# Weight splitting in the MLP up-projection: low part of every second 1024-column piece formed by an accumulating DMA

A Trainium2 kernel in Tile, reviewed for correctness before it was run.

## The reference

~~~python
import jax, jax.numpy as jnp
from jax import lax
import numpy as np
D_MODEL = 2048
BATCH = 1
SEQ = 256
DEPTH = 2
D_A = D_MODEL // 2
CONF_KERNEL = 31
D_B = D_MODEL // 2
FNET_GROUPS = 8
FNET_GROUP_CH = D_B // FNET_GROUPS
IN_EVEN = 2 * D_A + D_B
MIX_EVEN = D_A + D_B
D_C = D_MODEL // 2
SHORT_KERNEL = 3
MLA_HEADS = 8
Q_LORA = 512
KV_LORA = 256
QK_NOPE = 128
QK_ROPE = 64
V_HEAD = 128
QK_HEAD = QK_NOPE + QK_ROPE
D_ATT = MLA_HEADS * V_HEAD
IN_ODD = 3 * D_C + Q_LORA + KV_LORA + QK_ROPE
MIX_ODD = D_C + D_ATT
ROPE_THETA = 10000.0
Q_BLOCK = 128
D_FF = 4 * D_MODEL
EPS = 1e-6
kernel_name = "hybrid_conformer_fnet_shortconv_mla_encoder"
def rmsnorm(x, g):
    xf = x.astype(jnp.float32)
    y = xf * lax.rsqrt(jnp.mean(xf * xf, axis=-1, keepdims=True) + EPS)
    return (y * g.astype(jnp.float32)).astype(x.dtype)
def layernorm(x, g, b):
    xf = x.astype(jnp.float32)
    mu = jnp.mean(xf, axis=-1, keepdims=True)
    var = jnp.mean(jnp.square(xf - mu), axis=-1, keepdims=True)
    y = (xf - mu) * lax.rsqrt(var + EPS)
    return (y * g.astype(jnp.float32) + b.astype(jnp.float32)).astype(x.dtype)
def dwconv(x, w):
    k, c = w.shape
    pad = k // 2
    return lax.conv_general_dilated(
        x, w[:, None, :].astype(x.dtype), window_strides=(1,),
        padding=[(pad, pad)], dimension_numbers=("NWC", "WIO", "NWC"),
        feature_group_count=c)
def conformer_conv(u, conv_w, conv_b, ln_g, ln_b):
    val, gate = u[..., :D_A], u[..., D_A:]
    h = val * jax.nn.sigmoid(gate)
    h = dwconv(h, conv_w) + conv_b.astype(h.dtype)
    h = layernorm(h, ln_g, ln_b)
    return jax.nn.silu(h)
def fourier_mix(u):
    b, s, _ = u.shape
    z = u.astype(jnp.float32).reshape(b, s, FNET_GROUPS, FNET_GROUP_CH)
    f = jnp.fft.fftn(z, axes=(1, 3), norm="ortho")
    return jnp.real(f).reshape(b, s, D_B).astype(u.dtype)
def short_gated_conv(u, conv_w):
    b_gate = u[..., :D_C]
    c_gate = u[..., D_C:2 * D_C]
    h = u[..., 2 * D_C:]
    return b_gate * dwconv(c_gate * h, conv_w)
def rope_tables(seq):
    inv = 1.0 / (ROPE_THETA ** (jnp.arange(0, QK_ROPE, 2, dtype=jnp.float32) / QK_ROPE))
    ang = jnp.arange(seq, dtype=jnp.float32)[:, None] * inv[None, :]
    return jnp.cos(ang), jnp.sin(ang)
def apply_rope(x, cos, sin):
    half = x.shape[-1] // 2
    x1, x2 = x[..., :half], x[..., half:]
    cos = cos.astype(x.dtype)
    sin = sin.astype(x.dtype)
    return jnp.concatenate([x1 * cos - x2 * sin, x1 * sin + x2 * cos], axis=-1)
def mla(u, q_norm_g, w_uq, kv_norm_g, w_ukv, cos, sin):
    b, s, _ = u.shape
    c_q = u[..., :Q_LORA]
    c_kv = u[..., Q_LORA:Q_LORA + KV_LORA]
    k_r = u[..., Q_LORA + KV_LORA:]
    q = jnp.einsum('bsr,re->bse', rmsnorm(c_q, q_norm_g), w_uq)
    q = q.reshape(b, s, MLA_HEADS, QK_HEAD)
    q = jnp.concatenate([q[..., :QK_NOPE],
                         apply_rope(q[..., QK_NOPE:], cos[None, :, None, :], sin[None, :, None, :])], axis=-1)
    kv = jnp.einsum('bsr,re->bse', rmsnorm(c_kv, kv_norm_g), w_ukv)
    kv = kv.reshape(b, s, MLA_HEADS, QK_NOPE + V_HEAD)
    k_nope, v = kv[..., :QK_NOPE], kv[..., QK_NOPE:]
    k_r = apply_rope(k_r, cos[None], sin[None])
    k = jnp.concatenate([k_nope, jnp.broadcast_to(k_r[:, :, None, :], (b, s, MLA_HEADS, QK_ROPE))], axis=-1)
    scale = QK_HEAD ** -0.5
    nblk = s // Q_BLOCK
    qb = q.reshape(b, nblk, Q_BLOCK, MLA_HEADS, QK_HEAD).transpose(1, 0, 2, 3, 4)
    def attend(qblk):
        sc = jnp.einsum('bqhd,bkhd->bhqk', qblk, k).astype(jnp.float32) * scale
        p = jax.nn.softmax(sc, axis=-1).astype(v.dtype)
        return jnp.einsum('bhqk,bkhd->bqhd', p, v)
    o = lax.map(attend, qb)
    return o.transpose(1, 0, 2, 3, 4).reshape(b, s, D_ATT)
def sq_relu_mlp(h, w_up, w_down):
    a = jnp.einsum('bsd,df->bsf', h, w_up)
    a = jnp.square(jax.nn.relu(a))
    return jnp.einsum('bsf,fd->bsd', a, w_down)
def setup_inputs(seed: int = 0) -> dict:
    key = jax.random.key(seed)
    ks = iter(jax.random.split(key, 32))
    n_even = (DEPTH + 1) // 2
    n_odd = DEPTH // 2
    def w(shape, fan_in):
        return jax.random.normal(next(ks), shape, jnp.float32) * (fan_in ** -0.5)
    def gain(shape):
        return 1.0 + 0.01 * jax.random.normal(next(ks), shape, jnp.float32)
    def bias(shape):
        return 0.02 * jax.random.normal(next(ks), shape, jnp.float32)
    return {
        "x": jax.random.normal(next(ks), (BATCH, SEQ, D_MODEL), jnp.float32),
        "mix_norm_e": gain((n_even, D_MODEL)),
        "w_in_e": w((n_even, D_MODEL, IN_EVEN), D_MODEL),
        "conv_a_w": w((n_even, CONF_KERNEL, D_A), CONF_KERNEL),
        "conv_a_b": bias((n_even, D_A)),
        "ln_a_g": gain((n_even, D_A)),
        "ln_a_b": bias((n_even, D_A)),
        "w_out_e": w((n_even, MIX_EVEN, D_MODEL), MIX_EVEN),
        "mix_norm_o": gain((n_odd, D_MODEL)),
        "w_in_o": w((n_odd, D_MODEL, IN_ODD), D_MODEL),
        "conv_c_w": w((n_odd, SHORT_KERNEL, D_C), SHORT_KERNEL),
        "q_norm_g": gain((n_odd, Q_LORA)),
        "w_uq": w((n_odd, Q_LORA, MLA_HEADS * QK_HEAD), Q_LORA),
        "kv_norm_g": gain((n_odd, KV_LORA)),
        "w_ukv": w((n_odd, KV_LORA, MLA_HEADS * (QK_NOPE + V_HEAD)), KV_LORA),
        "w_out_o": w((n_odd, MIX_ODD, D_MODEL), MIX_ODD),
        "mlp_norm": gain((DEPTH, D_MODEL)),
        "w_up": w((DEPTH, D_MODEL, D_FF), D_MODEL),
        "w_down": w((DEPTH, D_FF, D_MODEL), D_FF),
        "final_norm": gain((D_MODEL,)),
    }
def reference(x, mix_norm_e, w_in_e, conv_a_w, conv_a_b, ln_a_g, ln_a_b, w_out_e,
              mix_norm_o, w_in_o, conv_c_w, q_norm_g, w_uq, kv_norm_g, w_ukv, w_out_o,
              mlp_norm, w_up, w_down, final_norm):
    cos, sin = rope_tables(x.shape[1])
    for i in range(DEPTH):
        j = i // 2
        if i % 2 == 0:
            h = rmsnorm(x, mix_norm_e[j])
            u = jnp.einsum('bsd,de->bse', h, w_in_e[j])
            ya = conformer_conv(u[..., :2 * D_A], conv_a_w[j], conv_a_b[j], ln_a_g[j], ln_a_b[j])
            yb = fourier_mix(u[..., 2 * D_A:])
            y = jnp.concatenate([ya, yb], axis=-1)
            x = x + jnp.einsum('bse,ed->bsd', y, w_out_e[j])
        else:
            h = rmsnorm(x, mix_norm_o[j])
            u = jnp.einsum('bsd,de->bse', h, w_in_o[j])
            yc = short_gated_conv(u[..., :3 * D_C], conv_c_w[j])
            yd = mla(u[..., 3 * D_C:], q_norm_g[j], w_uq[j], kv_norm_g[j], w_ukv[j], cos, sin)
            y = jnp.concatenate([yc, yd], axis=-1)
            x = x + jnp.einsum('bse,ed->bsd', y, w_out_o[j])
        x = x + sq_relu_mlp(rmsnorm(x, mlp_norm[i]), w_up[i], w_down[i])
    return rmsnorm(x, final_norm)
_first_inputs = setup_inputs
def setup_inputs(seed=0):
    import zlib
    import numpy as np
    out = dict(_first_inputs(seed))
    spreads = {}
    factors = {}
    for name, (base, spread) in spreads.items():
        noise = np.random.default_rng([zlib.crc32(name.encode()), seed]).standard_normal(out[name].shape)
        drawn = base * np.exp(spread * noise) if base else spread * noise
        out[name] = __import__('jax').numpy.asarray(drawn.astype(out[name].dtype))
    for name, factor in factors.items():
        out[name] = (out[name] * factor).astype(out[name].dtype)
    return out
_narrow_inputs = setup_inputs
def setup_inputs(seed=0):
    out = dict(_narrow_inputs(seed))
    wider = {'mix_norm_e': 8.36,
     'conv_a_b': 3.56,
     'ln_a_g': 11.04,
     'ln_a_b': 6.41,
     'mix_norm_o': 9.17,
     'q_norm_g': 12.0,
     'kv_norm_g': 12.0,
     'mlp_norm': 5.52,
     'final_norm': 6.55}
    for name, times in wider.items():
        mean = out[name].mean()
        out[name] = (mean + times * (out[name] - mean)).astype(out[name].dtype)
    return out
_drawn_inputs = setup_inputs
def setup_inputs(seed=0):
    import zlib
    import numpy as np
    out = dict(_drawn_inputs(seed))
    spreads = {}
    factors = {'q_norm_g': 8.0, 'kv_norm_g': 3.244}
    for name, (base, spread) in spreads.items():
        noise = np.random.default_rng([zlib.crc32(name.encode()), seed]).standard_normal(out[name].shape)
        drawn = base * np.exp(spread * noise) if base else spread * noise
        out[name] = __import__('jax').numpy.asarray(drawn.astype(out[name].dtype))
    for name, factor in factors.items():
        out[name] = (out[name] * factor).astype(out[name].dtype)
    return out
~~~

## The kernel before

This version passed the check below.

Parts that the change does not touch are left out, as marked.

~~~python
import math
from collections import deque
from contextlib import ExitStack
import numpy as np
import concourse.bass as bass
import concourse.tile as tile
from concourse import mybir
from concourse.masks import make_identity
from concourse._compat import with_exitstack
F32 = mybir.dt.float32
F32R = mybir.dt.float32r
BF16 = mybir.dt.bfloat16
AF = mybir.ActivationFunctionType
ALU = mybir.AluOpType
AX = mybir.AxisListType
P = 128
S = 256
D = 2048
EPS = 1e-6
CONVK = 31
PAD = CONVK // 2
HEADS = 8
QKH = 192
ROPE = 64
PIECE = 2048
HALF = 1024
WIDE = 17
PACE = [1, 2, 1.5, 0.25, 0, 2.3, 1.9, 1.5]
PACE_WIDE = [0, 0, 0.1, 0.7, 0.25, 0.35, 0.45, 0.8]
WHOLE = (1, 2)
SMALL = ["conv_w", "conv_b", "ln_g", "ln_b", "g_o", "conv_c", "q_g", "kv_g", "g_m0", "g_m1"]
SMALL_N = [8 * CONVK, 8, 8, 8, 16, 8 * 3, 4, 2, 16, 16]
@with_exitstack
def trunk_kernel(ctx, tc, x_in, x_t, small, w_in_e0, w_in_e, w_out_e, w_in_o, w_lat2, w_uqn, w_uqr, w_ukv, w_out_o,
                 w_up0, w_up1, w_dn0, w_dn1, g_fin, dft_s, dft_c, rope, out):
    nc = tc.nc
    PSUM = bass.MemoryType.PSUM
    const = ctx.enter_context(tc.tile_pool(name="const", bufs=1))
    rawp = ctx.enter_context(tc.tile_pool(name="rawp", bufs=3))
    whp = ctx.enter_context(tc.tile_pool(name="whp", bufs=4))
    wlp = ctx.enter_context(tc.tile_pool(name="wlp", bufs=4))
    a8p = ctx.enter_context(tc.tile_pool(name="a8p", bufs=8))
    stg = ctx.enter_context(tc.tile_pool(name="stg", bufs=2))
    tiny = ctx.enter_context(tc.tile_pool(name="tiny", bufs=4))
    accp = ctx.enter_context(tc.tile_pool(name="accp", bufs=4, space=PSUM))
    tpp = ctx.enter_context(tc.tile_pool(name="tpp", bufs=4, space=PSUM))
    xs = const.tile([P, 2, D], F32, name="xs")
    sm = const.tile([P, sum(SMALL_N)], F32, name="sm")
    ident = const.tile([P, P], F32, name="ident")
    mhalf = const.tile([P, 2], F32, name="mhalf")
    ones = const.tile([P, 1], F32, name="ones")
    def load_raw(dram, n):
        raw = rawp.tile([P, PIECE], F32, tag="raw", name="raw")
        nc.sync.dma_start(out=raw[:, :n], in_=dram)
        return raw
    def split_piece(raw, o, n):
        hi = whp.tile([P, HALF], F32R, tag="whi", name="whi")
        lo = wlp.tile([P, HALF], F32R, tag="wlo", name="wlo")
        nc.scalar.copy(out=hi[:, :n], in_=raw[:, o:o + n])
        nc.vector.tensor_tensor(out=lo[:, :n], in0=raw[:, o:o + n], in1=hi[:, :n].bitcast(F32), op=ALU.subtract)
        return hi, lo
    xv = x_in.rearrange("(t p) d -> p t d", p=P)
    make_identity(nc, ident)
    nc.vector.memset(mhalf, -0.5)
    nc.vector.memset(ones, 1.0)
    def smv(name):
        i = SMALL.index(name)
        o = sum(SMALL_N[:i])
        return sm[:, o:o + SMALL_N[i]]
    bg = deque()
    bgw = deque()
    rate = [1, 0]
    pace = [0, 0]
    def step():
        for q, credit in ((bg, 0), (bgw, 1)):
            pace[credit] += rate[credit]
            while pace[credit] >= 1:
                pace[credit] -= 1
                if q:
                    q.popleft()()
    def flush():
        for q in (bg, bgw):
            while q:
                q.popleft()()
    def mm3(outs, hi, lo, rhi, rlo, first, last):
        nc.tensor.matmul(out=outs, lhsT=hi, rhs=rhi, start=first, stop=False)
        nc.tensor.matmul(out=outs, lhsT=hi, rhs=rlo, start=False, stop=False)
        nc.tensor.matmul(out=outs, lhsT=lo, rhs=rhi, start=False, stop=last)
    def linear(act, kts, w, k0, n, pool=None, tag="acc", hooks=None, quiet=False, plan=(4, 4, 4, 4), acc=None, close=True,
               halves=False, done=None):
        pool = pool or accp
        first = acc is None
        if first and not halves:
            acc = [pool.tile([P, 512], F32, tag=tag, name=f"{tag}{t}") for t in range(2)]
        last = len(kts) - 1
        parts = []
        raw = None
        loads = deque(plan)
        per = 4 if n == S else 2
        end = 0
        for i, kt in enumerate(kts):
            if i == end:
                start, end = i, min(i + loads.popleft(), len(kts))
                raw = load_raw(w[:, (k0 + i) * n:(k0 + end) * n], (end - i) * n)
            if (i - start) % per == 0:
                m = min(per, end - i)
                part = split_piece(raw, (i - start) * n, m * n)
                parts += [(part, j) for j in range(m)]
            if hooks and i in hooks:
                for f in hooks[i]:
                    f()
            if not quiet:
                step()
            if not halves:
                for t in range(2):
                    mm_kt(acc, t, act[kt], *parts[i], n, first and i == 0, close and i == last)
        if halves:
            for t, c0, c1 in ((0, 0, n), (1, 0, S), (1, S, n)):
                a = pool.tile([P, 512], F32, tag=tag, name=f"{tag}{t}{c0}")
                for i, kt in enumerate(kts):
                    mm_kt([a, a], t, act[kt], *parts[i], n, i == 0, i == last, c0, c1)
                done(a, t, c0, c1)
        return acc
    def linear32(act, kts, w, k0, hooks=None, acc=None, close=True):
        first = acc is None
        if first:
            acc = [accp.tile([P, 512], F32, tag="acc", name=f"acc{t}") for t in range(2)]
        for i, kt in enumerate(kts):
            if i % 4 == 0:
                raw = load_raw(w[:, (k0 + i) * 512:(k0 + i + 4) * 512], 2048)
            for f in (hooks or {}).get(i, ()):
                f()
            step()
            for t in range(2):
                nc.tensor.matmul(out=acc[t], lhsT=act[:, kt, t * P:(t + 1) * P],
                                 rhs=raw[:, (i % 4) * 512:(i % 4 + 1) * 512],
                                 start=first and i == 0, stop=close and i == len(kts) - 1)
        return acc
    def mm_kt(acc, t, a, part, j, n, first, last, c0=0, c1=None):
        sl = slice(t * P, (t + 1) * P)
        hi, lo = part
        c1 = c1 or n
        ws = slice(j * n + c0, j * n + c1)
        mm3(acc[t][:, c0:c1], a[0][:, sl], a[1][:, sl], hi[:, ws], lo[:, ws], first, last)
    def act_tiles(nk, name):
        out = []
        for u in range(nk // 4):
            a = a8p.tile([P, 4, 2, S], F32R, tag="a8", name=f"{name}{u}")
            for k in range(4):
                out.append((a[:, k, 0, :], a[:, k, 1, :], a[:, k].rearrange("p b s -> p (b s)"), a, k))
        return out
    def linear_T(act, w, hooks):
        acc = [accp.tile([P, 512], F32, tag="acc", name=f"accT{j}") for j in range(2)]
        for kt in range(16):
            if kt % 8 == 0:
                raw = load_raw(w[:, kt * S:(kt + 8) * S], PIECE)
            if kt % 4 == 0:
                hi, lo = split_piece(raw, (kt % 8) * S, HALF)
            for f in hooks.get(kt, ()):
                f()
            step()
            for j in range(2):
                sl = slice((kt % 4) * S + j * P, (kt % 4) * S + (j + 1) * P)
                if kt > 0:
                    nc.tensor.matmul(out=acc[j][:, S:], lhsT=lo[:, sl], rhs=act[kt][0], start=False, stop=False)
                nc.tensor.matmul(out=acc[j], lhsT=hi[:, sl], rhs=act[kt][2], start=kt == 0, stop=kt == 15)
                if kt == 0:
                    nc.tensor.matmul(out=acc[j][:, S:], lhsT=lo[:, sl], rhs=act[kt][0], start=False, stop=False)
        return acc
    def split_from(src, hi, lo, scale=None):
        if scale is None:
            nc.scalar.copy(out=hi, in_=src)
            nc.vector.tensor_tensor(out=lo, in0=src, in1=hi.bitcast(F32), op=ALU.subtract)
        else:
            nc.scalar.activation(out=hi, in_=src, func=AF.Copy, scale=scale)
            nc.vector.scalar_tensor_tensor(out=lo, in0=src, scalar=scale, in1=hi.bitcast(F32),
                                           op0=ALU.mult, op1=ALU.subtract)
    def transpose_pairs(src, k_of, kts, act, g):
        for k0 in range(0, len(kts), 2):
            tp = tpp.tile([P, 2, S], F32, tag="tp", name="tp")
            pair = kts[k0:k0 + 2]
            for j, kt in enumerate(pair):
                for t in range(2):
                    nc.tensor.transpose(out=tp[:, j, t * P:(t + 1) * P], in_=src(t, kt), identity=ident)
            for j, kt in enumerate(pair):
                split_from(tp[:, j, :], act[kt][0], act[kt][1], None if g is None else g[:, kt:kt + 1])
    def xT_chunk(n, act, g):
        transpose_pairs(lambda t, kt: xs[:, t, kt * P:(kt + 1) * P], None, list(range(4 * n, 4 * n + 4)), act, g)
    def sumsq(ss, n):
        for t in range(2):
            junk = stg.tile([P, 512], BF16, tag="junk", name="junk", bufs=1)
            nc.scalar.activation(out=junk, in_=xs[:, t, n * 512:(n + 1) * 512], func=AF.Square,
                                 accum_out=ss[:, t, n:n + 1])
    def rstd_of(ss, n, count, name):
        v = tiny.tile([P, 2], F32, tag="v", name=f"{name}v")
        if n > 1:
            nc.vector.tensor_reduce(out=v, in_=ss[:, :, :n], axis=AX.X, op=ALU.add)
        else:
            nc.vector.tensor_copy(out=v, in_=ss[:, :, 0])
        nc.vector.tensor_scalar(out=v, in0=v, scalar1=1.0 / count, scalar2=EPS, op0=ALU.mult, op1=ALU.add)
        r = const.tile([P, 2], F32, name=f"{name}r")
        nc.gpsimd.tensor_tensor(out=r, in0=v, in1=mhalf, op=ALU.pow)
        return r
    def new_ss(name):
        return const.tile([P, 2, 4], F32, name=f"{name}s")
    def add_x(acc, n, scale=None, ts=(0, 1)):
        for t in ts:
            sl = xs[:, t, n * 512:(n + 1) * 512]
            if scale is None:
                nc.vector.tensor_tensor(out=sl, in0=acc[t], in1=sl, op=ALU.add)
            else:
                nc.vector.scalar_tensor_tensor(out=sl, in0=acc[t], scalar=scale[:, t:t + 1], in1=sl,
                                               op0=ALU.mult, op1=ALU.add)
    def square_of(r, name):
        r2 = const.tile([P, 2], F32, name=name)
        nc.vector.tensor_tensor(out=r2, in0=r, in1=r, op=ALU.mult)
        return r2
    class NormIn:
        def __init__(self, name, g):
            self.name, self.g = name, g
            self.act = act_tiles(16, name)
            self.ss = new_ss(name)
            self.r = None
        def stats(self, n):
            sumsq(self.ss, n)
            if n == 3:
                self.r = rstd_of(self.ss, 4, D, self.name)
        def chunk(self, n):
            xT_chunk(n, self.act, self.g)
    m0 = ExitStack()
    mp = m0.enter_context(tc.tile_pool(name="mix0", bufs=1))
    hp = mp.tile([P, 8, S + 2 * PAD], F32, name="hp")
    nc.gpsimd.memset(hp, 0.0)
    tab_s = mp.tile([P, 2, S], F32, name="tab_s")
    tab_c = mp.tile([P, 256], F32, name="tab_c")
    xg = mp.tile([P, 16 + 2 * S], F32, name="xg")
    ge = xg[:, :16]
    ni = NormIn("n0", ge)
    xt = [a8p.tile([P, 8, S], F32, tag="a8", name=f"xt{u}") for u in range(2)]
    def xt_of(kt):
        return xg[:, 16 + kt * S:16 + (kt + 1) * S] if kt < 2 else xt[kt // 8][:, kt % 8, :]
    def xt_load(a, b):
        src = x_t[:, 16 + a * S:16 + b * S]
        if a == 0:
            nc.sync.dma_start(out=xg, in_=x_t[:, :16 + b * S])
        else:
            nc.sync.dma_start(out=xt[a // 8][:, a % 8:(b - 1) % 8 + 1, :].rearrange("p k s -> p (k s)"), in_=src)
    def xt_split(kt):
        split_from(xt_of(kt), ni.act[kt][0], ni.act[kt][1], ge[:, kt:kt + 1])
    def load_x(n):
        nc.sync.dma_start(out=xs[:, :, n * 512:(n + 1) * 512], in_=xv[:, :, n * 512:(n + 1) * 512])
    def load_dft():
        nc.sync.dma_start(out=tab_s.rearrange("p a b -> p (a b)"), in_=dft_s)
        nc.sync.dma_start(out=tab_c, in_=dft_c)
    cw = smv("conv_w")
    cb = smv("conv_b")
    def conv_taps(cts):
        fs = []
        def first(ct):
            def f():
                nc.vector.tensor_scalar(out=co[:, ct, :], in0=hp[:, ct, 0:S],
                                        scalar1=cw[:, ct * CONVK:ct * CONVK + 1], scalar2=cb[:, ct:ct + 1],
                                        op0=ALU.mult, op1=ALU.add)
            f.ct = ct
            return f
        def tap(ct, j):
            def f():
                nc.vector.scalar_tensor_tensor(out=co[:, ct, :], in0=hp[:, ct, j:j + S],
                                               scalar=cw[:, ct * CONVK + j:ct * CONVK + j + 1], in1=co[:, ct, :],
                                               op0=ALU.mult, op1=ALU.add)
            f.ct = ct
            return f
        for c0 in range(0, len(cts), 2):
            for ct in cts[c0:c0 + 2]:
                fs.append(first(ct))
            for j in range(1, CONVK - WIDE):
                for ct in cts[c0:c0 + 2]:
                    fs.append(tap(ct, j))
        return fs
    def wide_taps(c):
        def tap(j):
            def f():
                pr = mp.tile([P, 4, S], F32, name="prod", tag="prod", bufs=2)
                for k in range(4):
                    ct = c + k
                    nc.scalar.activation(out=pr[:, k, :], in_=hp[:, ct, j:j + S], func=AF.Copy,
                                         scale=cw[:, ct * CONVK + j:ct * CONVK + j + 1])
                nc.vector.tensor_tensor(out=co[:, c:c + 4, :], in0=co[:, c:c + 4, :], in1=pr, op=ALU.add)
            return f
        fs = []
        for j in range(CONVK - WIDE, CONVK):
            fs.append(tap(j))
        return fs
    lnst = mp.tile([P, 2, 4, 6], F32, name="lnst")
    lnx = mp.tile([P, 2, 4 * S], F32, name="lnx")
    def ln_in(c):
        def f():
            while bg and bg[0].ct <= c + 1:
                bg.popleft()()
            nj = 2
            tp = tpp.tile([P, 2, nj * P], F32, tag="tp", name="tp")
            for t in range(2):
                for j in range(nj):
                    nc.tensor.transpose(out=tp[:, t, j * P:(j + 1) * P], in_=co[:, c + j, t * P:(t + 1) * P],
                                        identity=ident)
            x = lnx[:, :, c * P:(c + nj) * P]
            nc.scalar.copy(out=x, in_=tp)
            for t in range(2):
                nc.vector.bn_stats(out=lnst[:, t, c // 2, :], in_=x[:, t, :])
        return f
    def glu_T(c, hs):
        def f():
            nj = hs[0].shape[-1] // P
            tp = tpp.tile([P, nj, S], F32, tag="tp", name="tp")
            for j in range(nj):
                for t in range(2):
                    nc.tensor.transpose(out=tp[:, j, t * P:(t + 1) * P], in_=hs[t][:, j * P:(j + 1) * P],
                                        identity=ident)
            with tc.high_priority(offset=200):
                nc.scalar.copy(out=hp[:, c:c + nj, PAD:PAD + S], in_=tp)
            fs = conv_taps(list(range(c, c + nj)))
            for g in fs[:nj]:
                g()
            bg.extend(fs[nj:])
            if c % 4 == 2:
                bgw.extend(wide_taps(c - 2) + [ln_in(c - 2), ln_in(c)])
        return f
    def glu(c, acc):
        h0 = S if c > 1 else P
        hs = []
        for t in range(2):
            sg = mp.tile([P, h0], F32, tag="sg", name="sg", bufs=2)
            h = mp.tile([P, h0], F32, name="glu", tag="glu", bufs=2)
            with tc.high_priority(offset=200):
                nc.scalar.activation(out=sg, in_=acc[t][:, h0:2 * h0], func=AF.Sigmoid, scale=ni.r[:, t:t + 1])
                nc.vector.scalar_tensor_tensor(out=h, in0=acc[t][:, :h0], scalar=ni.r[:, t:t + 1], in1=sg,
                                               op0=ALU.mult, op1=ALU.mult)
            hs.append(h)
        return hs
    co = a8p.tile([P, 8, S], F32, tag="a8", name="co")
    sq = a8p.tile([P, 2, 4 * S], F32, tag="a8", name="sq")
    def xt_squares(u):
        k = 4 * (u % 2)
        if u == 0:
            nc.scalar.activation(out=sq[:, 0, :2 * S], in_=xg[:, 16:], func=AF.Square)
            k = 2
        src = xt[u // 2][:, k:4 * (u % 2) + 4, :].rearrange("p k s -> p (k s)")
        nc.scalar.activation(out=sq[:, min(u, 1), (2 * S if u == 0 else 0):], in_=src, func=AF.Square)
        if u > 0:
            nc.vector.tensor_tensor(out=sq[:, 0, :], in0=sq[:, 0, :], in1=sq[:, 1, :], op=ALU.add)
    def xt_rstd():
        for m in (2 * S, S):
            nc.vector.tensor_tensor(out=sq[:, 0, :m], in0=sq[:, 0, :m], in1=sq[:, 0, m:2 * m], op=ALU.add)
        tp = tpp.tile([P, 2], F32, tag="tp", name="ssum")
        for t in range(2):
            nc.tensor.matmul(out=tp[:, t:t + 1], lhsT=sq[:, 0, t * P:(t + 1) * P], rhs=ones, start=True, stop=True)
        v = tiny.tile([P, 2], F32, tag="v", name="n0v")
        nc.vector.tensor_scalar(out=v, in0=tp, scalar1=1.0 / D, scalar2=EPS, op0=ALU.mult, op1=ALU.add)
        ni.r = const.tile([P, 2], F32, name="n0r")
        nc.gpsimd.tensor_tensor(out=ni.r, in0=v, in1=mhalf, op=ALU.pow)
    acc0 = [[accp.tile([P, 512], F32, tag="acc", name=f"acc{h}{t}") for t in range(2)] for h in range(2)]
    w0 = {}
    def w0_load(h, a, b):
        part = split_piece(load_raw(w_in_e0[h][:, a * S:b * S], (b - a) * S), 0, (b - a) * S)
        for k in range(a, b):
            w0[h, k] = part, k - a
# ... lines 367 to 425 left out
    yb32 = a8p.tile([P, 8, S], F32, tag="a8", name="yb32")
    yb_h = a8p.tile([P, 8, S], F32R, tag="a8", name="ybh")
    yb_l = a8p.tile([P, 8, S], F32R, tag="a8", name="ybl")
    yb = [(yb_h[:, k, :], yb_l[:, k, :]) for k in range(8)]
    def fnet(i, us):
        vs = {}
        def stage1(pr):
            tp = tpp.tile([P, 2, S], F32, tag="tp", name="tp")
# ... lines 434 to 438 left out
            v = mp.tile([P, 2, S], F32, name="v", tag="v", bufs=2)
            with tc.high_priority(offset=200):
                nc.scalar.copy(out=v, in_=tp)
            vs[pr] = v
        def stage2(pr):
            v = vs.pop(pr)
            H = S // 2
            ab = []
            for cs, (a, b) in enumerate(((0, H + 1), (H, S))):
                tp = tpp.tile([P, 512], F32, tag="tp", name="tp")
# ... lines 449 to 453 left out
            b = mp.tile([P, 2, H], F32, name="dftb", tag="dftb", bufs=1)
            with tc.high_priority(offset=200):
                nc.scalar.copy(out=b, in_=ab[1])
                nc.scalar.copy(out=y[:, :, 0:S:H], in_=ab[0][:, :, 0:H + 1:H])
                nc.vector.tensor_tensor(out=y[:, :, 1:H], in0=ab[0][:, :, 1:H], in1=b[:, :, 1:], op=ALU.add)
                nc.vector.tensor_tensor(out=y[:, :, S - 1:H:-1], in0=ab[0][:, :, 1:H], in1=b[:, :, 1:],
                                        op=ALU.subtract)
                split_from(y, yb_h[:, k:k + 2, :], yb_l[:, k:k + 2, :])
        return [lambda: stage1(0), lambda: stage1(1), lambda: stage2(0), lambda: stage2(1)]
    for i in range(2):
# ... lines 464 to 466 left out
        for t in range(2):
            u = mp.tile([P, 512], F32, name=f"u{t}", tag="u", bufs=2)
            with tc.high_priority(offset=200):
                nc.scalar.activation(out=u, in_=acc[t], func=AF.Copy, scale=ni.r[:, t:t + 1])
            us.append(u)
        fs = fnet(i, us)
# ... lines 473 to 488 left out
    mv = tiny.tile([P, 2, 2], F32, tag="mv", name="mv")
    for t in range(2):
        nc.vector.bn_aggr(out=mv[:, t, :], in_=lnst[:, t].rearrange("p a b -> p (a b)"))
    var = tiny.tile([P, 2], F32, tag="v", name="lnv")
    nc.vector.tensor_scalar(out=var, in0=mv[:, :, 1], scalar1=EPS, scalar2=None, op0=ALU.add)
    lnr = tiny.tile([P, 2], F32, tag="lnr", name="lnr")
    nc.gpsimd.tensor_tensor(out=lnr, in0=var, in1=mhalf, op=ALU.pow)
    zs = {}
    for i in range(2):
        for t in range(2):
            z = stg.tile([P, 512], F32, tag="stg", name="z", bufs=4)
# ... lines 500 to 504 left out
    for c0 in range(0, 8, 2):
        tp = tpp.tile([P, 2, S], F32, tag="tp", name="tp")
# ... lines 507 to 511 left out
        for j in range(2):
            ct = c0 + j
            y = mp.tile([P, S], F32, tag="y", name="y", bufs=2)
            nc.scalar.activation(out=y, in_=tp[:, j, :], func=AF.Silu, scale=lng[:, ct:ct + 1], bias=lnb[:, ct:ct + 1])
            nc.vector.tensor_copy(out=ya[ct][0], in_=y)
            nc.vector.tensor_tensor(out=ya[ct][1], in0=y, in1=ya[ct][0].bitcast(F32), op=ALU.subtract)
    class Final:
        def __init__(self, gf):
            self.gf = gf
            self.ss = const.tile([P, 2, 5], F32, name="nfs")
            nc.vector.memset(self.ss[:, 0, 4:], 0.0)
        def part(self, t, i, a, b, gain=True):
            sl = xs[:, t, a:b]
            junk = stg.tile([P, 512], BF16, tag="junk", name="junk", bufs=1)
            nc.scalar.activation(out=junk[:, :b - a], in_=sl, func=AF.Square, accum_out=self.ss[:, t, i:i + 1])
            if gain:
                nc.vector.tensor_tensor(out=sl, in0=sl, in1=self.gf[:, a:b], op=ALU.mult)
# ... lines 529 to 533 left out
        def last(self, acc, t, c0, c1, r2):
            a, b = 3 * 512 + c0, 3 * 512 + c1
            sl = xs[:, t, a:b]
            nc.vector.scalar_tensor_tensor(out=sl, in0=acc[:, c0:c1], scalar=r2[:, t:t + 1], in1=sl,
                                           op0=ALU.mult, op1=ALU.add)
            self.part(t, 4 if c0 else 3, a, b, gain=c1 < 512)
            if c1 < 512:
                return
            v = tiny.tile([P, 1], F32, tag="fv", name="fv")
            nc.vector.tensor_reduce(out=v, in_=self.ss[:, t, :], axis=AX.X, op=ALU.add)
            nc.vector.tensor_scalar(out=v, in0=v, scalar1=1.0 / D, scalar2=EPS, op0=ALU.mult, op1=ALU.add)
            r = tiny.tile([P, 1], F32, tag="fr", name="fr")
            nc.gpsimd.tensor_tensor(out=r, in0=v, in1=mhalf[:, 0:1], op=ALU.pow)
            ov = out.rearrange("(t p) d -> p t d", p=P)
            nc.vector.tensor_scalar(out=xs[:, t, :512], in0=xs[:, t, :512], scalar1=r, scalar2=None, op0=ALU.mult)
            nc.sync.dma_start(out=ov[:, t, :512], in_=xs[:, t, :512])
            nc.scalar.activation(out=xs[:, t, 512:1152], in_=xs[:, t, 512:1152], func=AF.Copy, scale=r)
            nc.scalar.dma_start(out=ov[:, t, 512:1152], in_=xs[:, t, 512:1152])
            nc.vector.tensor_scalar(out=xs[:, t, 1152:a], in0=xs[:, t, 1152:a], scalar1=r, scalar2=None, op0=ALU.mult)
            nc.vector.scalar_tensor_tensor(out=sl, in0=sl, scalar=r, in1=self.gf[:, a:], op0=ALU.mult, op1=ALU.mult)
            nc.sync.dma_start(out=ov[:, t, 1152:], in_=xs[:, t, 1152:])
    def mlp(ni, pend, w_up, w_dn, nxt):
        G = 8
        hT = {}
        def up(g, pend):
            hT[g] = act_tiles(8, "hT")
            for c in range(4):
                acc = linear_T(ni.act, w_up[4 * g + c], pend)
                pend = {}
                z = stg.tile([P, 2, S], F32, tag="stg", name="z", bufs=4)
                for j in range(2):
                    nc.scalar.copy(out=z[:, j, :], in_=acc[j][:, S:])
                    nc.vector.tensor_tensor(out=z[:, j, :], in0=acc[j][:, :S], in1=z[:, j, :], op=ALU.add)
                h = stg.tile([P, 2, S], F32, tag="stg", name="h", bufs=4)
                nc.vector.scalar_tensor_tensor(out=h, in0=z, scalar=0.0, in1=z, op0=ALU.max, op1=ALU.mult)
# ... lines 569 to 618 left out
    mp = m1.enter_context(tc.tile_pool(name="mix1", bufs=1))
    rp = mp.tile([P, 2, ROPE], F32, name="rp")
# ... lines 621 to 625 left out
    def rope_apply(t, n, src, dst):
        a = mp.tile([P, n, 32], F32, tag="ra", name="ra", bufs=2)
        b = mp.tile([P, n, 32], F32, tag="rb", name="rb", bufs=2)
# ... lines 629 to 631 left out
        a = mp.tile([P, n, 32], F32, tag="ra", name="ra", bufs=2)
        b = mp.tile([P, n, 32], F32, tag="rb", name="rb", bufs=2)
        nc.vector.tensor_tensor(out=a, in0=src(0), in1=sin_b(t, n), op=ALU.mult)
        nc.vector.tensor_tensor(out=b, in0=src(1), in1=cos_b(t, n), op=ALU.mult)
        nc.vector.tensor_tensor(out=dst(1), in0=a, in1=b, op=ALU.add)
    SC = QKH ** -0.5
    accq = linear(ni.act, list(range(16)), w_in_o[6], 0, 512, hooks=pend)
    cq = [mp.tile([P, 512], F32, name=f"cq{t}", tag="cs", bufs=2) for t in range(2)]
    ckv = [stg.tile([P, 512], F32, name=f"ckv{t}", tag="stg", bufs=4) for t in range(2)]
    kr2 = mp.tile([P, 2, 2, P], F32, name="kr2")
    nc.gpsimd.memset(kr2, 0.0)
    qss = mp.tile([P, 2, 1], F32, name="qss")
    kss = mp.tile([P, 2, 1], F32, name="kss")
    def squares(src, n, acc):
        junk = stg.tile([P, 512], BF16, tag="junk", name="junk", bufs=1)
        nc.scalar.activation(out=junk[:, :n], in_=src, func=AF.Square, accum_out=acc)
    for t in range(2):
        nc.scalar.activation(out=cq[t], in_=accq[t], func=AF.Copy, scale=ni.r[:, t:t + 1])
        squares(cq[t], 512, qss[:, t, :])
    rq = rstd_of(qss, 1, 512, "rq")
    scq = const.tile([P, 2], F32, name="scq")
    nscq = const.tile([P, 2], F32, name="nscq")
    nc.vector.tensor_scalar(out=scq, in0=rq, scalar1=SC, scalar2=None, op0=ALU.mult)
    nc.vector.tensor_scalar(out=nscq, in0=rq, scalar1=-SC, scalar2=None, op0=ALU.mult)
    cqT_h = mp.tile([P, 4, S], F32R, name="cqTh")
    cqT_l = mp.tile([P, 4, S], F32R, name="cqTl")
    cqT = [(cqT_h[:, k, :], cqT_l[:, k, :]) for k in range(4)]
    kvT_h = mp.tile([P, 2, S], F32R, name="kvTh")
    kvT_l = mp.tile([P, 2, S], F32R, name="kvTl")
    kvT = [(kvT_h[:, k, :], kvT_l[:, k, :]) for k in range(2)]
    krT_h = mp.tile([P, 2, S], F32R, name="krTh")
    krT_l = mp.tile([P, 2, S], F32R, name="krTl")
    acck = linear(ni.act, list(range(16)), w_lat2, 0, 320, hooks={3: [lambda: transpose_pairs(
        lambda t, kt: cq[t][:, kt * P:(kt + 1) * P], None, [0, 1, 2, 3], cqT, smv("q_g"))]})
    for t in range(2):
        nc.scalar.activation(out=ckv[t][:, :320], in_=acck[t][:, :320], func=AF.Copy, scale=ni.r[:, t:t + 1])
        squares(ckv[t][:, :256], 256, kss[:, t, :])
    rkv = rstd_of(kss, 1, 256, "rkv")
    for t in range(2):
        nc.scalar.activation(out=ckv[t][:, :256], in_=ckv[t][:, :256], func=AF.Copy, scale=rkv[:, t:t + 1])
        def src(half, t=t):
            return ckv[t][:, 256 + 32 * half:288 + 32 * half].rearrange("p (o c) -> p o c", o=1)
        rope_apply(t, 1, src, lambda half, t=t: kr2[:, t, 0:1, 32 * half:32 * half + 32])
        nc.vector.tensor_copy(out=kr2[:, t, 1, 64:128], in_=kr2[:, t, 0, 0:64])
    yd_h = a8p.tile([P, 8, S], F32R, tag="a8", name="ydh")
    yd_l = a8p.tile([P, 8, S], F32R, tag="a8", name="ydl")
    def kv_T():
        transpose_pairs(lambda t, kt: ckv[t][:, kt * P:(kt + 1) * P], None, [0, 1], kvT, smv("kv_g"))
    def kr_T():
        tp = tpp.tile([P, 2, S], F32, tag="tp", name="tp")
# ... lines 682 to 685 left out
    qr = mp.tile([P, 2, HEADS * ROPE], F32, name="qr")
# ... lines 687 to 696 left out
    def attn_pair(j):
        st = {}
        def pair_T(act, hi, lo, at, name):
            h = mp.tile([P, 2, S], F32R, name=f"{name}h", tag=f"{name}h", bufs=1)
            l = mp.tile([P, 2, S], F32R, name=f"{name}l", tag=f"{name}l", bufs=1)
            tp = tpp.tile([P, 2, S], F32, tag="tp", name="tp")
            for hh in range(2):
                for kt, (a_hi, a_lo) in enumerate(act):
                    sl = slice(at(kt, hh), at(kt, hh) + P)
                    mm3(tp[:, hh, :], hi[:, sl], lo[:, sl], a_hi, a_lo, kt == 0, kt == len(act) - 1)
            split_from(tp, h, l)
            return h, l
        def q_T():
            hi, lo = split_piece(load_raw(w_uqn[j], HALF), 0, HALF)
            st["qT"] = pair_T(cqT, hi, lo, lambda kt, hh: kt * S + hh * P, "qT")
        def kv_lin():
            hi, lo = split_piece(load_raw(w_ukv[j], HALF), 0, HALF)
            st["kT"] = pair_T(kvT, hi, lo, lambda kt, hh: kt * 512 + hh * S, "kT")
            vh = mp.tile([P, 2, 2, P], F32R, name="vh", tag="vh", bufs=1)
            vl = mp.tile([P, 2, 2, P], F32R, name="vl", tag="vl", bufs=1)
            tp = tpp.tile([P, 2, 2, P], F32, tag="tp", name="tp")
            wv = [w.rearrange("p (k h c d) -> p k h c d", k=2, h=2, c=2)[:, :, :, 1, :] for w in (hi, lo)]
            for t in range(2):
                sl = slice(t * P, (t + 1) * P)
# ... lines 721 to 724 left out
        def qr_T():
            h = mp.tile([P, S], F32R, name="qrTh", tag="qrTh", bufs=1)
            l = mp.tile([P, S], F32R, name="qrTl", tag="qrTl", bufs=1)
            tp = tpp.tile([P, 512], F32, tag="tp", name="tp")
# ... lines 729 to 732 left out
        def scores(hh):
            def f():
                tp = tpp.tile([P, 2, S], F32, tag="tp", name="tp")
# ... lines 736 to 742 left out
                mx = tiny.tile([P, 2], F32, tag="mx", name="mx")
                nc.vector.tensor_reduce(out=mx, in_=tp, axis=AX.X, op=ALU.max)
                nm = tiny.tile([P, 2], F32, tag="nm", name="nm")
                nc.vector.tensor_tensor(out=nm, in0=mx, in1=nscq, op=ALU.mult)
                pr = mp.tile([P, 2, S], F32, name="pr", tag="pr", bufs=1)
                sme = tiny.tile([P, 2], F32, tag="sme", name="sme")
                for qt in range(2):
                    nc.scalar.activation(out=pr[:, qt, :], in_=tp[:, qt, :], func=AF.Exp, scale=scq[:, qt:qt + 1],
                                         bias=nm[:, qt:qt + 1], accum_out=sme[:, qt:qt + 1])
                ri = tiny.tile([P, 2], F32, tag="ri", name="ri")
# ... lines 753 to 758 left out
        def p_T(hh):
            def f():
                pr = st["p", hh]
                h = mp.tile([P, 2, S], F32R, name="pTh", tag="pTh", bufs=1)
                l = mp.tile([P, 2, S], F32R, name="pTl", tag="pTl", bufs=1)
                tp = tpp.tile([P, 2, S], F32, tag="tp", name="tp")
# ... lines 765 to 771 left out
        def pv(hh):
            def f():
                h, l = st["pT", hh]
                tp = tpp.tile([P, 512], F32, tag="tp", name="tp")
# ... lines 776 to 791 left out
    chp = mp.tile([P, 4, S + 2], F32, name="chp")
    nc.gpsimd.memset(chp, 0.0)
    ccw = smv("conv_c")
    cc = mp.tile([P, 4, S], F32, name="cc")
    def ch_T(i, hs):
        def f():
            for t in range(2):
                tp = tpp.tile([P, 4, P], F32, tag="tp", name="tp")
                for c in range(4):
                    nc.tensor.transpose(out=tp[:, c, :], in_=hs[t][:, c * P:(c + 1) * P], identity=ident)
                nc.scalar.copy(out=chp[:, :, 1 + t * P:1 + (t + 1) * P], in_=tp)
            for c in range(4):
                ct = 4 * i + c
                nc.vector.tensor_scalar(out=cc[:, c, :], in0=chp[:, c, 0:S], scalar1=ccw[:, 3 * ct:3 * ct + 1],
                                        scalar2=None, op0=ALU.mult)
                for j in range(1, 3):
                    nc.vector.scalar_tensor_tensor(out=cc[:, c, :], in0=chp[:, c, j:j + S],
                                                   scalar=ccw[:, 3 * ct + j:3 * ct + j + 1], in1=cc[:, c, :],
                                                   op0=ALU.mult, op1=ALU.add)
        return f
    yc = act_tiles(8, "yc")
    def b_T(i, bs):
        def f():
            for c0 in range(0, 4, 2):
                tp = tpp.tile([P, 2, S], F32, tag="tp", name="tp")
# ... lines 817 to 821 left out
                y = stg.tile([P, 2, S], F32, tag="stg", name="yy", bufs=4)
# ... lines 823 to 827 left out
    for i in range(2):
        acc = linear(ni.act, list(range(16)), w_in_o[2 + i], 0, 512, hooks=pend)
        cs = []
        for t in range(2):
            c = mp.tile([P, 512], F32, name=f"cs{t}", tag="cs", bufs=2)
            nc.scalar.activation(out=c, in_=acc[t], func=AF.Copy, scale=ni.r[:, t:t + 1])
            cs.append(c)
        acc = linear(ni.act, list(range(16)), w_in_o[4 + i], 0, 512)
        hs = []
        for t in range(2):
            h = stg.tile([P, 512], F32, tag="stg", name="chs", bufs=4)
# ... lines 839 to 843 left out
        for t in range(2):
            b = stg.tile([P, 512], F32, tag="stg", name="bs", bufs=4)
            nc.scalar.activation(out=b, in_=acc[t], func=AF.Copy, scale=ni.r[:, t:t + 1])
            bs.append(b)
        pend = {3: [b_T(i, bs)]}
# ... lines 849 to 859 left out
    fp = ctx.enter_context(tc.tile_pool(name="fin", bufs=1))
    gf = fp.tile([P, D], F32, name="gf")
    nc.gpsimd.dma_start(out=gf, in_=g_fin.broadcast_to([P, D]))
    mlp(ni, pend, w_up1, w_dn1, Final(gf))
def _chunks(w, kt, n=512):
    K, N = w.shape
# ... lines 866 to 882 left out
def kernel(**inputs):
# ... lines 884 to 923 left out
    for k, a in arrays.items():
        feed[f"in_{k}"] = a
        ap = nc.dram_tensor(f"in_{k}", a.shape, F32, kind="ExternalInput").ap()
        aps.append(ap[0] if k in ("w_lat2", "w_uqr") else ap)
    o = nc.dram_tensor("out_0", (S, D), F32, kind="ExternalOutput").ap()
# ... lines 929 to 933 left out
~~~

## The change

The change takes work off the Vector engine in `linear_T`, where every weight piece is split into a rounded high part and a residual low part. For the second 1024 columns of each loaded 2048-column block, the Scalar engine writes the negated rounded weight into `lo`. A GpSimd-issued DMA with `accum_op=ALU.add` then adds the original weight from DRAM, leaving weight minus high part. The high part is still a Scalar-engine copy, and the first half of each block keeps the old `split_piece` path.

~~~diff
--- before.py
+++ after.py
@@ -57,8 +57,15 @@
         hi = whp.tile([P, HALF], F32R, tag="whi", name="whi")
         lo = wlp.tile([P, HALF], F32R, tag="wlo", name="wlo")
         nc.scalar.copy(out=hi[:, :n], in_=raw[:, o:o + n])
         nc.vector.tensor_tensor(out=lo[:, :n], in0=raw[:, o:o + n], in1=hi[:, :n].bitcast(F32), op=ALU.subtract)
+        return hi, lo
+    def split_dma(raw, o, dram):
+        hi = whp.tile([P, HALF], F32R, tag="whi", name="whi")
+        lo = wlp.tile([P, HALF], F32R, tag="wlo", name="wlo")
+        nc.scalar.activation(out=lo, in_=raw[:, o:o + HALF], func=AF.Copy, scale=-1.0)
+        nc.gpsimd.dma_start(out=lo, in_=dram, accum_op=ALU.add)
+        nc.scalar.copy(out=hi, in_=raw[:, o:o + HALF])
         return hi, lo
     xv = x_in.rearrange("(t p) d -> p t d", p=P)
     make_identity(nc, ident)
     nc.vector.memset(mhalf, -0.5)
@@ -153,10 +160,12 @@
         acc = [accp.tile([P, 512], F32, tag="acc", name=f"accT{j}") for j in range(2)]
         for kt in range(16):
             if kt % 8 == 0:
                 raw = load_raw(w[:, kt * S:(kt + 8) * S], PIECE)
-            if kt % 4 == 0:
-                hi, lo = split_piece(raw, (kt % 8) * S, HALF)
+            if kt % 8 == 0:
+                hi, lo = split_piece(raw, 0, HALF)
+            elif kt % 4 == 0:
+                hi, lo = split_dma(raw, HALF, w[:, kt * S:(kt + 4) * S])
             for f in hooks.get(kt, ()):
                 f()
             step()
             for j in range(2):
~~~

## The check

The check is the build for the chip, then a run in the instruction-level simulator with its race detector on. The run must end, and the outputs must be finite and agree with the reference within bounds. The ways it can end:

A. it passes
B. a data race: two accesses to the same memory (SBUF, PSUM or DRAM) that nothing orders, a PSUM bank conflict among them
C. a semaphore race: a wait that different increments can meet, or an increment or clear that is not ordered with a wait and can change what the wait sees
D. deadlock or hang: instructions wait on each other for ever, whether the build finds the cycle, the simulator stops, or the run times out
E. NaN or inf turns up in an output or on the way
F. wrong values: finite, but they differ from the reference by more than the check allows
G. a read of memory that was never written or still holds another tile's data, or an access out of bounds
H. the build refuses the kernel: no space, an operand or instruction that the hardware rules do not allow, or a check of the builder such as low-precision accumulation
I. the chip stops the program with an error

## The review, before the run

**Indices.** `raw` is loaded at kt 0 and 8 with `w[:, kt * S:(kt + 8) * S]`, 2048 columns.
- The new branch fires at kt 4 and 12. The old offset there was (kt % 8) * 256 = 1024, which is the `HALF` now passed.
- The DRAM slice is columns 1024:2048 at kt 4 and 3072:4096 at kt 12. These are the columns held in `raw[:, 1024:2048]` each time.
- Source and destination are both [128, 1024].
- The consumer slices `(kt % 4) * S + j * P` are unchanged.

**Order on `lo`.** The Scalar activation writes `lo`, the DMA reads and rewrites it, and the matmuls with `lhsT=lo[:, sl]` read it.
- All three name the same tile. Activation to DMA is a tracked write-after-write dependency, and DMA to matmul is read-after-write.
- The DMA's hidden read of `lo` is covered, because the whole DMA waits for the activation.
- The next tile in the slot waits for every accessor of the old one.
- Each destination element is named once, so no two writes of one DMA meet.
- The DRAM weights are only read, by this DMA and by `load_raw`.

**Order on `hi` and `raw`.** `hi` is now written after `lo`, but the two have separate tags and pools. `raw` has only Scalar readers for this half, and its release waits for them.

**Slots and deadlock.** `whp` and `wlp` have four slots each, and each piece takes one of both. A piece waits for the matmuls of an earlier piece in its slot, which need only earlier work. The GpSimd queue also carries the `pow` instructions, and its new DMA waits on a Scalar write that depends on nothing later in that queue. There is no cycle.

**Counts.** 32 calls per MLP, two MLPs and two pieces per call give 128 accumulating DMAs of 512 KiB. Each has one contiguous 4 KiB run per partition, which is modest for the descriptor ring. Completion semaphores are generated, as for the existing DMAs.

**Numerics.** `func=AF.Copy, scale=-1.0` is an exact negation before rounding to F32R, and rounding is sign-symmetric, so `lo` starts as exactly -hi. Weight minus hi is exact in fp32. The residual is short enough that rounding it to F32R costs no more than the old subtract did. The PSUM accumulation order is unchanged, with kt 0 still opening both halves of the bank.

**The place that deserves the least trust** is `nc.gpsimd.dma_start(out=lo, in_=dram, accum_op=ALU.add)`. The source is F32 and `lo` is F32R. The Trainium skill's page "DMA: Bandwidth & Descriptors" counts an F32R destination as a cast. It gives both cast and accumulate to the GpSimd queue, so the issuing engine is right. It does not say that one DMA may do both. Two failures are possible here:
- The builder may refuse accumulate together with a cast, or refuse a DMA as producer of an F32R matmul operand.
- If the source were rounded to F32R before the add, the sum would be hi - hi = 0. Half the up-projection contraction would lose its low weight part. That is a finite error from weight rounding alone, fed in the first layer into attention with enlarged query gains.

Neither is supported by a stated rule. If the add is done in fp32 and the result is then stored, or if the bits are stored without rounding, `lo` is correct.

**Uninitialised reads.** The activation writes all 1024 columns before the accumulate reads them. The matmuls use no columns beyond those.

Chances: A 0.50, B 0.04, C 0.02, D 0.04, E 0.01, F 0.14, G 0.02, H 0.22, I 0.01.

Forecast: A

## The result

The version passed the check. It also gave the right result on a Trainium2 chip.

## Which parts matter

Each of these was run through the same check:

- the change without its part at lines 157 to 158 (from `if kt % 4 == 0:`) of the kernel before: passed the check

## Why

The version built, ran clean under the race detector, agreed with the reference, and gave the right result on a Trainium2 chip. The reasons below come from the code; the run confirms only the whole.

**Order on `lo`.** `nc.scalar.activation(out=lo, ...)` writes all 1024 columns. `nc.gpsimd.dma_start(out=lo, in_=dram, accum_op=ALU.add)` then reads and rewrites the same bytes, and the matmuls with `lhsT=lo[:, sl]` read them. The Trainium skill's page "DMA: Bandwidth & Descriptors" states that an accumulating DMA reads its destination and writes it later, with nothing holding the bytes in between. The DMA must therefore follow the activation, and the matmuls must follow the DMA. All of them name one tile, so dependency tracking supplies both waits. Placing the DMA before the activation would have made it accumulate onto bytes not yet written for this tile, and the activation would then have erased the sum (not run).

**The right columns.** The new branch is taken at kt 4 and 12, because `if kt % 8 == 0` catches kt 0 and 8 first. At kt 4, `raw` holds columns 0 to 2047 and the DMA reads `w[:, kt * S:(kt + 4) * S]`, columns 1024 to 2047. At kt 12, `raw` holds 2048 to 4095 and the DMA reads 3072 to 4095. Both match `raw[:, HALF:2 * HALF]`. Writing the DRAM slice with `(kt % 8) * S` would have been right at kt 4 but would have fetched 1024 to 2047 again at kt 12. There `lo` would have been the difference of two unrelated weights (not run).

**The split.** `scale=-1.0` makes `lo` start as the rounded negative of the weight, and `hi` is the rounded weight. Both conversions run on the Scalar engine from the same `raw` columns. If rounding is symmetric in sign, `lo` starts as exactly -hi, and adding the weight, if it is not rounded before the add, leaves the residual that `split_piece` computes. Without the minus sign `lo` would be about twice the weight (not run). A first value rounded differently from `hi` would leave `hi + lo` off by the difference.

**The issuing queue.** The same page ties accumulation, and casting, to DMAs issued from GpSimd, and counts an F32R destination as a cast. The `nc.gpsimd` call satisfies both. The build accepted the accumulate into an F32R tile and the matmuls that read it. By that page, `nc.sync` in this line would not be allowed (not run).

**Slots and progress.** `whi` and `wlo` have four slots each, and each call of `split_dma` takes one of both, as `split_piece` does. In `linear_T` the slot that a piece reuses is freed by the accesses of an earlier piece, the last of them its matmuls, which come before it in code order. The new DMA waits for a Scalar write that needs nothing later in the GpSimd queue. The run ended, as this predicts.

**What the run with a part left out adds.** With the part at the call site left out, the check also passes. The only call of `split_dma` sits in that part, so this is in effect the earlier kernel. It says nothing about which step inside `split_dma` is essential.

**Not settled.** No run shows whether the weight is rounded to F32R before the add or the sum is rounded after it. Nor does any show how far the check would tolerate a lost low part in these pieces. Whether the change saves time is also not shown.

## On a chip

The skill's DMA page says that an accumulate does not hold its destination between its read and its write, which is why the waits around it are needed; a simulator pass alone leaves open how the hardware rounds an add into an F32R tile. The chip run reported above gave the right result for this version; it does not show the intermediate values of `lo`.

## The review in hindsight

The forecast was right. The deciding steps were the column count, which found that "These are the columns held in `raw[:, 1024:2048]` each time", and the order on `lo`, where "the whole DMA waits for the activation". Together they closed two faults that such a change can bring, a wrong DRAM slice and an unordered accumulate; the review's own chances put more weight on a refusal by the builder.

The doubt kept open, that the builder might refuse an accumulate together with a cast, is answered by the build. The other doubt, a source rounded before the add, is not refuted outright: the outputs agreed, but no run shows `lo` itself.

One step is firmer than its support. "rounding is sign-symmetric, so `lo` starts as exactly -hi" rests on no line or page; the passing result fits it without proving it.

## What to carry to other kernels

When a computed result is replaced by an engine write followed by an accumulating DMA, check that the write covers every byte the DMA will read, and that both it and the later readers are ordered with the DMA, because the accumulate does not hold its destination in between. Check that the DRAM slice names the same elements as the on-chip copy at every trip that takes the branch, above all where one index is taken modulo the block and the other is not. Check also that the issuing queue is the one that allows accumulation and casting.
